# Splitting the constant-table load into separately signalled pieces placed among the first weight loads

A Trainium2 kernel in raw Bass, reviewed for correctness before it was run.

## The reference

~~~python
import jax, jax.numpy as jnp
from jax import lax
import numpy as np
D_MODEL = 1024
BATCH = 1
SEQ = 256
DEPTH = 2
HEAD_DIM = 64
A_HEADS = 8
A_KV_HEADS = 2
A_WIDTH = A_HEADS * HEAD_DIM
A_KV_WIDTH = A_KV_HEADS * HEAD_DIM
IDX_HEADS = 4
IDX_DIM = 64
IDX_SCALE = (IDX_HEADS * IDX_DIM) ** -0.5
TOPK_MAX = 256
POOL_WINDOWS = (2, 4, 8, 16)
POOL_GROUP = 128
POOL_WIDTH = POOL_GROUP * len(POOL_WINDOWS)
EVEN_MIX_WIDTH = A_WIDTH + POOL_WIDTH
EVEN_IN_COLS = A_WIDTH + 2 * A_KV_WIDTH + IDX_HEADS * IDX_DIM + IDX_DIM + IDX_HEADS + POOL_WIDTH
C_HEADS = 16
C_WIDTH = C_HEADS * HEAD_DIM
D_FF = -(-8 * D_MODEL // (3 * 256)) * 256
N_EVEN = (DEPTH + 1) // 2
N_ODD = DEPTH // 2
Q_BLOCK = 128
EPS = 1e-6
def rms_norm(x, g):
    x32 = x.astype(jnp.float32)
    y = x32 * lax.rsqrt(jnp.mean(x32 * x32, axis=-1, keepdims=True) + EPS)
    return (y * g.astype(jnp.float32)).astype(x.dtype)
def to_blocks(a):
    b, t = a.shape[:2]
    a = a.reshape((b, t // Q_BLOCK, Q_BLOCK) + a.shape[2:])
    return jnp.moveaxis(a, 1, 0)
def from_blocks(a):
    a = jnp.moveaxis(a, 0, 1)
    return a.reshape((a.shape[0], a.shape[1] * a.shape[2]) + a.shape[3:])
def dsa_attention(q, k, v, q_idx, k_idx, w_idx):
    b, t = q.shape[:2]
    n_sel = min(TOPK_MAX, t // 4)
    rep = A_HEADS // A_KV_HEADS
    key_pos = jnp.arange(t)
    gather = jax.vmap(lambda kv, ids: kv[ids])
    def block(args):
        qb, qib, wb, start = args
        q_pos = start + jnp.arange(Q_BLOCK)
        causal = key_pos[None, :] <= q_pos[:, None]
        rel = jax.nn.relu(jnp.einsum('bthd,bsd->bths', qib, k_idx).astype(jnp.float32))
        score = jnp.einsum('bths,bth->bts', rel, wb.astype(jnp.float32)) * IDX_SCALE
        score = jnp.where(causal[None], score, -jnp.inf)
        _, sel = lax.top_k(score, n_sel)
        k_sel = gather(k, sel)
        v_sel = gather(v, sel)
        valid = sel <= q_pos[None, :, None]
        qg = qb.reshape(b, Q_BLOCK, A_KV_HEADS, rep, HEAD_DIM)
        logits = jnp.einsum('btgrd,btkgd->btgrk', qg, k_sel).astype(jnp.float32) * (HEAD_DIM ** -0.5)
        logits = jnp.where(valid[:, :, None, None, :], logits, -jnp.inf)
        p = jax.nn.softmax(logits, axis=-1).astype(v.dtype)
        o = jnp.einsum('btgrk,btkgd->btgrd', p, v_sel)
        return o.reshape(b, Q_BLOCK, A_WIDTH)
    starts = jnp.arange(t // Q_BLOCK) * Q_BLOCK
    out = lax.map(block, (to_blocks(q), to_blocks(q_idx), to_blocks(w_idx), starts))
    return from_blocks(out)
def multiscale_pool(u, pool_w, pool_scale):
    b, t, _ = u.shape
    groups = u.astype(jnp.float32).reshape(b, t, len(POOL_WINDOWS), POOL_GROUP)
    c0 = jnp.pad(jnp.cumsum(groups, axis=1), ((0, 0), (1, 0), (0, 0), (0, 0)))
    pos = jnp.arange(1, t + 1, dtype=jnp.float32)
    outs = []
    for g, w in enumerate(POOL_WINDOWS):
        cg = c0[:, :, g]
        hi = cg[:, 1:]
        lo = jnp.pad(cg[:, :t + 1 - w], ((0, 0), (w - 1, 0), (0, 0)))
        count = jnp.minimum(pos, float(w))[None, :, None]
        outs.append((hi - lo) / count - groups[:, :, g])
    mixed = jnp.stack(outs, axis=2)
    y = jnp.einsum('btgc,gcd->btgd', mixed, pool_w.astype(jnp.float32))
    return (y.reshape(b, t, POOL_WIDTH) * pool_scale.astype(jnp.float32)).astype(u.dtype)
def stick_breaking_attention(q, k, v):
    b, t = q.shape[:2]
    key_pos = jnp.arange(t)
    def block(args):
        qb, start = args
        q_pos = start + jnp.arange(Q_BLOCK)
        strict = key_pos[None, :] < q_pos[:, None]
        z = jnp.einsum('bthd,bshd->bhts', qb, k).astype(jnp.float32) * (HEAD_DIM ** -0.5)
        brk = jnp.where(strict, jax.nn.softplus(z), 0.0)
        later = jnp.pad(brk[..., 1:], ((0, 0), (0, 0), (0, 0), (0, 1)))
        remain = lax.cumsum(later, axis=3, reverse=True)
        log_a = jax.nn.log_sigmoid(z) - remain
        a = jnp.where(strict, jnp.exp(log_a), 0.0).astype(v.dtype)
        o = jnp.einsum('bhts,bshd->bthd', a, v)
        return o.reshape(b, Q_BLOCK, C_WIDTH)
    starts = jnp.arange(t // Q_BLOCK) * Q_BLOCK
    out = lax.map(block, (to_blocks(q), starts))
    return from_blocks(out)
def even_mixer(h, w_in, w_out, q_g, k_g, pool_w, pool_scale):
    b, t, _ = h.shape
    proj = h @ w_in
    sizes = [A_WIDTH, A_KV_WIDTH, A_KV_WIDTH, IDX_HEADS * IDX_DIM, IDX_DIM, IDX_HEADS]
    offsets = np.cumsum(sizes).tolist()
    q, k, v, qi, ki, wi, u = jnp.split(proj, offsets, axis=-1)
    q = rms_norm(q.reshape(b, t, A_HEADS, HEAD_DIM), q_g)
    k = rms_norm(k.reshape(b, t, A_KV_HEADS, HEAD_DIM), k_g)
    v = v.reshape(b, t, A_KV_HEADS, HEAD_DIM)
    attn = dsa_attention(q, k, v, qi.reshape(b, t, IDX_HEADS, IDX_DIM), ki, wi)
    pooled = multiscale_pool(u, pool_w, pool_scale)
    return jnp.concatenate([attn, pooled], axis=-1) @ w_out
def odd_mixer(h, w_qkv, w_out):
    b, t, _ = h.shape
    q, k, v = jnp.split((h @ w_qkv).reshape(b, t, 3, C_HEADS, HEAD_DIM), 3, axis=2)
    o = stick_breaking_attention(q[:, :, 0], k[:, :, 0], v[:, :, 0])
    return o @ w_out
def swiglu(h, w1, w3, w2):
    return (jax.nn.silu(h @ w1) * (h @ w3)) @ w2
def first_inputs(seed: int = 0) -> dict:
    key = jax.random.key(seed)
    ks = jax.random.split(key, 16)
    f32 = jnp.float32
    def dense(k, shape):
        return jax.random.normal(k, shape, f32) * (shape[-2] ** -0.5)
    def gain(k, shape, s):
        return 1.0 + s * jax.random.normal(k, shape, f32)
    return {
        'x': jax.random.normal(ks[0], (BATCH, SEQ, D_MODEL), f32),
        'norm_mix_g': gain(ks[1], (DEPTH, D_MODEL), 0.05),
        'norm_ffn_g': gain(ks[2], (DEPTH, D_MODEL), 0.05),
        'ev_w_in': dense(ks[3], (N_EVEN, D_MODEL, EVEN_IN_COLS)),
        'ev_w_out': dense(ks[4], (N_EVEN, EVEN_MIX_WIDTH, D_MODEL)),
        'ev_q_norm_g': gain(ks[5], (N_EVEN, HEAD_DIM), 0.05),
        'ev_k_norm_g': gain(ks[6], (N_EVEN, HEAD_DIM), 0.05),
        'ev_pool_w': dense(ks[7], (N_EVEN, len(POOL_WINDOWS), POOL_GROUP, POOL_GROUP)),
        'ev_pool_scale': gain(ks[8], (N_EVEN, POOL_WIDTH), 0.1),
        'od_w_qkv': dense(ks[9], (N_ODD, D_MODEL, 3 * C_WIDTH)),
        'od_w_out': dense(ks[10], (N_ODD, C_WIDTH, D_MODEL)),
        'ffn_w1': dense(ks[11], (DEPTH, D_MODEL, D_FF)),
        'ffn_w3': dense(ks[12], (DEPTH, D_MODEL, D_FF)),
        'ffn_w2': dense(ks[13], (DEPTH, D_FF, D_MODEL)),
    }
def first_block(x, norm_mix_g, norm_ffn_g, ev_w_in, ev_w_out, ev_q_norm_g, ev_k_norm_g,
              ev_pool_w, ev_pool_scale, od_w_qkv, od_w_out, ffn_w1, ffn_w3, ffn_w2):
    for layer in range(DEPTH):
        i = layer // 2
        h = rms_norm(x, norm_mix_g[layer])
        if layer % 2 == 0:
            x = x + even_mixer(h, ev_w_in[i], ev_w_out[i], ev_q_norm_g[i], ev_k_norm_g[i],
                               ev_pool_w[i], ev_pool_scale[i])
        else:
            x = x + odd_mixer(h, od_w_qkv[i], od_w_out[i])
        h = rms_norm(x, norm_ffn_g[layer])
        x = x + swiglu(h, ffn_w1[layer], ffn_w3[layer], ffn_w2[layer])
    return x
DEPTH_2 = 1
RET_HEADS = 4
RET_DK = 128
RET_DV = 256
RET_CHUNK = 128
ROPE_BASE = 10000.0
MOBA_HEADS = 8
MOBA_DH = 64
MOBA_BLOCK = 256
MOBA_TOPK = 3
MOBA_QBLOCK = 64
FFN_HIDDEN = ((8 * D_MODEL + 3 * 256 - 1) // (3 * 256)) * 256
RET_QK = RET_HEADS * RET_DK
RET_V = RET_HEADS * RET_DV
MOBA_W = MOBA_HEADS * MOBA_DH
IN_SPLITS = (RET_QK, RET_QK, RET_V, RET_V, MOBA_W, MOBA_W, MOBA_W, D_MODEL, D_MODEL)
IN_COLS = sum(IN_SPLITS)
RMS_EPS = 1e-6
GN_EPS = 1e-5
NEG = -1e30
def rmsnorm(x, w):
    xf = x.astype(jnp.float32)
    y = xf * lax.rsqrt(jnp.mean(xf * xf, axis=-1, keepdims=True) + RMS_EPS)
    return (y * w.astype(jnp.float32)).astype(x.dtype)
def rotary(x, pos):
    half = x.shape[-1] // 2
    inv = ROPE_BASE ** (-jnp.arange(half, dtype=jnp.float32) / half)
    ang = pos.astype(jnp.float32)[:, None] * inv[None, :]
    cos = jnp.cos(ang)[None, :, None, :].astype(x.dtype)
    sin = jnp.sin(ang)[None, :, None, :].astype(x.dtype)
    x1, x2 = x[..., :half], x[..., half:]
    return jnp.concatenate([x1 * cos - x2 * sin, x2 * cos + x1 * sin], axis=-1)
def retention(q, k, v):
    B, S, H, _ = q.shape
    dv = v.shape[-1]
    C = RET_CHUNK
    NC = S // C
    dt = q.dtype
    def chunks(t):
        return t.reshape(B, NC, C, H, t.shape[-1]).transpose(0, 3, 1, 2, 4)
    qc, kc, vc = chunks(q), chunks(k), chunks(v)
    lg = jnp.log1p(-jnp.exp2(-5.0 - jnp.arange(H, dtype=jnp.float32)))
    idx = jnp.arange(C, dtype=jnp.float32)
    diff = idx[:, None] - idx[None, :]
    dmat = jnp.where(diff >= 0, jnp.exp(jnp.maximum(diff, 0.0)[None] * lg[:, None, None]), 0.0).astype(dt)
    xi = jnp.exp((idx + 1.0)[None, :] * lg[:, None]).astype(dt)
    zeta = jnp.exp((C - 1.0 - idx)[None, :] * lg[:, None]).astype(dt)
    g_chunk = jnp.exp(C * lg).astype(dt)
    scores = jnp.einsum('bhcnd,bhcmd->bhcnm', qc, kc) * dmat[None, :, None]
    o_inner = jnp.einsum('bhcnm,bhcme->bhcne', scores, vc)
    upd = jnp.einsum('bhcmd,bhcme->bhcde', kc * zeta[None, :, None, :, None], vc)
    upd = jnp.moveaxis(upd, 2, 0)
    def step(state, u):
        return g_chunk[None, :, None, None] * state + u, state
    _, r_prev = lax.scan(step, jnp.zeros_like(upd[0]), upd)
    r_prev = jnp.moveaxis(r_prev, 0, 2)
    o_cross = jnp.einsum('bhcnd,bhcde->bhcne', qc * xi[None, :, None, :, None], r_prev)
    o = (o_inner + o_cross).transpose(0, 2, 3, 1, 4).reshape(B, S, H, dv)
    of = o.astype(jnp.float32)
    mu = jnp.mean(of, axis=-1, keepdims=True)
    var = jnp.mean(jnp.square(of - mu), axis=-1, keepdims=True)
    o = ((of - mu) * lax.rsqrt(var + GN_EPS)).astype(dt)
    return o.reshape(B, S, H * dv)
def gather_blocks(blocks, sel):
    return jax.vmap(jax.vmap(lambda bl, ix: bl[ix]))(blocks, sel)
def moba_attention(q, k, v):
    B, S, H, dh = q.shape
    BLK, QB = MOBA_BLOCK, MOBA_QBLOCK
    sp = ((S + BLK - 1) // BLK) * BLK
    pad = ((0, 0), (0, sp - S), (0, 0), (0, 0))
    qh = jnp.pad(q, pad).transpose(0, 2, 1, 3)
    kh = jnp.pad(k, pad).transpose(0, 2, 1, 3)
    vh = jnp.pad(v, pad).transpose(0, 2, 1, 3)
    nb = sp // BLK
    kb = kh.reshape(B, H, nb, BLK, dh)
    vb = vh.reshape(B, H, nb, BLK, dh)
    kbar = jnp.mean(kb, axis=3)
    topk = min(MOBA_TOPK, nb)
    scale = dh ** -0.5
    n_qb = sp // QB
    def one_block(qi):
        start = qi * QB
        blk = start // BLK
        qb = lax.dynamic_slice_in_dim(qh, start, QB, axis=2)
        gate = jnp.einsum('bhqd,bhnd->bhqn', qb, kbar).astype(jnp.float32)
        gate = jnp.where(jnp.arange(nb)[None, None, None, :] < blk, gate, NEG)
        _, sel = lax.top_k(gate, topk)
        valid = sel < blk
        ks = gather_blocks(kb, sel)
        vs = gather_blocks(vb, sel)
        s_sel = jnp.einsum('bhqd,bhqkjd->bhqkj', qb, ks).astype(jnp.float32) * scale
        s_sel = jnp.where(valid[..., None], s_sel, NEG).reshape(B, H, QB, topk * BLK)
        k_own = lax.dynamic_index_in_dim(kb, blk, axis=2, keepdims=False)
        v_own = lax.dynamic_index_in_dim(vb, blk, axis=2, keepdims=False)
        s_own = jnp.einsum('bhqd,bhjd->bhqj', qb, k_own).astype(jnp.float32) * scale
        qpos = start + jnp.arange(QB)
        kpos = blk * BLK + jnp.arange(BLK)
        s_own = jnp.where(kpos[None, :] <= qpos[:, None], s_own, NEG)
        p = jax.nn.softmax(jnp.concatenate([s_sel, s_own], axis=-1), axis=-1)
        p_sel = p[..., :topk * BLK].reshape(B, H, QB, topk, BLK).astype(v.dtype)
        p_own = p[..., topk * BLK:].astype(v.dtype)
        return (jnp.einsum('bhqkj,bhqkjd->bhqd', p_sel, vs)
                + jnp.einsum('bhqj,bhjd->bhqd', p_own, v_own))
    out = lax.map(one_block, jnp.arange(n_qb))
    out = out.transpose(1, 0, 3, 2, 4).reshape(B, sp, H * dh)
    return out[:, :S]
def second_inputs(seed: int = 0) -> dict:
    key = jax.random.key(seed)
    ks = jax.random.split(key, 12)
    def w(k, shape, fan_in):
        return jax.random.normal(k, shape, jnp.float32) * fan_in ** -0.5
    def gain(k, shape):
        return 1.0 + 0.02 * jax.random.normal(k, shape, jnp.float32)
    return {
        "x": jax.random.normal(ks[0], (BATCH, SEQ, D_MODEL), jnp.float32),
        "norm1_w": gain(ks[1], (DEPTH_2, D_MODEL)),
        "w_in": w(ks[2], (DEPTH_2, D_MODEL, IN_COLS), D_MODEL),
        "q_norm_w": gain(ks[3], (DEPTH_2, MOBA_DH)),
        "k_norm_w": gain(ks[4], (DEPTH_2, MOBA_DH)),
        "w_ret_out": w(ks[5], (DEPTH_2, RET_V, D_MODEL), RET_V),
        "w_moba_out": w(ks[6], (DEPTH_2, MOBA_W, D_MODEL), MOBA_W),
        "w_o": w(ks[7], (DEPTH_2, D_MODEL, D_MODEL), D_MODEL),
        "norm2_w": gain(ks[8], (DEPTH_2, D_MODEL)),
        "w_ffn_gate": w(ks[9], (DEPTH_2, D_MODEL, FFN_HIDDEN), D_MODEL),
        "w_ffn_up": w(ks[10], (DEPTH_2, D_MODEL, FFN_HIDDEN), D_MODEL),
        "w_ffn_down": w(ks[11], (DEPTH_2, FFN_HIDDEN, D_MODEL), FFN_HIDDEN),
    }
def second_block(x, norm1_w, w_in, q_norm_w, k_norm_w, w_ret_out, w_moba_out, w_o,
              norm2_w, w_ffn_gate, w_ffn_up, w_ffn_down):
    B, S, _ = x.shape
    pos = jnp.arange(S)
    split_points = [int(v) for v in np.cumsum(IN_SPLITS)[:-1]]
    for l in range(DEPTH_2):
        h = rmsnorm(x, norm1_w[l])
        proj = h @ w_in[l]
        rq, rk, rv, rg, mq, mk, mv, ga, gb = jnp.split(proj, split_points, axis=-1)
        rq = rotary(rq.reshape(B, S, RET_HEADS, RET_DK), pos)
        rk = rotary(rk.reshape(B, S, RET_HEADS, RET_DK), pos) * (RET_DK ** -0.5)
        rv = rv.reshape(B, S, RET_HEADS, RET_DV)
        ret = jax.nn.silu(rg) * retention(rq, rk, rv)
        a = ret @ w_ret_out[l]
        mq = rmsnorm(mq.reshape(B, S, MOBA_HEADS, MOBA_DH), q_norm_w[l])
        mk = rmsnorm(mk.reshape(B, S, MOBA_HEADS, MOBA_DH), k_norm_w[l])
        mv = mv.reshape(B, S, MOBA_HEADS, MOBA_DH)
        b = moba_attention(mq, mk, mv) @ w_moba_out[l]
        mix = jax.nn.sigmoid(ga) * a + jax.nn.sigmoid(gb) * b
        x = x + mix @ w_o[l]
        h2 = rmsnorm(x, norm2_w[l])
        f = (jax.nn.silu(h2 @ w_ffn_gate[l]) * (h2 @ w_ffn_up[l])) @ w_ffn_down[l]
        x = x + f
    return x
def setup_inputs(seed=0):
    out = dict(first_inputs(seed))
    for name, value in second_inputs(seed + 1).items():
        if name != "x":
            out[name + "_2"] = value
    return out
def reference(
    x, norm_mix_g, norm_ffn_g, ev_w_in, ev_w_out, ev_q_norm_g, ev_k_norm_g, ev_pool_w,
    ev_pool_scale, od_w_qkv, od_w_out, ffn_w1, ffn_w3, ffn_w2, norm1_w_2, w_in_2, q_norm_w_2,
    k_norm_w_2, w_ret_out_2, w_moba_out_2, w_o_2, norm2_w_2, w_ffn_gate_2, w_ffn_up_2,
    w_ffn_down_2,
):
    x = first_block(
        x, norm_mix_g, norm_ffn_g, ev_w_in, ev_w_out, ev_q_norm_g, ev_k_norm_g, ev_pool_w,
        ev_pool_scale, od_w_qkv, od_w_out, ffn_w1, ffn_w3, ffn_w2,
    )
    return second_block(
        x, norm1_w_2, w_in_2, q_norm_w_2, k_norm_w_2, w_ret_out_2, w_moba_out_2, w_o_2,
        norm2_w_2, w_ffn_gate_2, w_ffn_up_2, w_ffn_down_2,
    )
_drawn_inputs = setup_inputs
def setup_inputs(seed=0):
    import zlib
    import numpy as np
    out = dict(_drawn_inputs(seed))
    spreads = {}
    factors = {'ev_q_norm_g': 5.926,
     'ev_k_norm_g': 5.84,
     'norm1_w_2': 6.104,
     'q_norm_w_2': 8.0,
     'k_norm_w_2': 8.0,
     'norm2_w_2': 5.477}
    for name, (base, spread) in spreads.items():
        noise = np.random.default_rng([zlib.crc32(name.encode()), seed]).standard_normal(out[name].shape)
        drawn = base * np.exp(spread * noise) if base else spread * noise
        out[name] = __import__('jax').numpy.asarray(drawn.astype(out[name].dtype))
    for name, factor in factors.items():
        out[name] = (out[name] * factor).astype(out[name].dtype)
    return out
~~~

## The kernel before

This version passed the check below.

Parts that the change does not touch are left out, as marked.

~~~python
from contextlib import ExitStack
import concourse.bass as bass
from concourse import mybir
import numpy as np
F32 = mybir.dt.float32
F32R = mybir.dt.float32r
ALU = mybir.AluOpType
ACT = mybir.ActivationFunctionType
AX_X = mybir.AxisListType.X
P = 128
SEQ = 256
NT = SEQ // P
D = 1024
KD = D // P
HD = 64
FF = 2816
FC = 256
FSTEPS = FF // FC
EPS = 1e-6
GN_EPS = 1e-5
N_SEL = 64
IDX_HEADS = 4
IDX_SCALE = (IDX_HEADS * HD) ** -0.5
QK_SCALE = HD ** -0.5
RET_HEADS = 4
RET_DV = 256
RET_SCALE = 128 ** -0.5
MASKED = -(2.0 ** 100)
TAKEN = -(2.0 ** 127)
TRI = P + SEQ
UNIT = 2048
RING = 3
SETS = SET_A, SET_B, SET_C = (0, 1), (2, 3), (4, 5)
TALL_MID, TALL_LOW = (2, 3, 4, 5), (0, 1, 2, 3)
TALL_ENDS, TALL_SPLIT = (6, 7, 0, 1), (0, 1, 4, 5)
XT_BANKS = ((6, 7), (2, 3))
E_LB, M_LB = (0, 1), (4, 5)
KW_BANK, KW_T_BANK = 4, 5
PT_BANK, PV_BANK = 6, 7
CONST_COLS = {}
# ... lines 41 to 45 left out
CONST_N = _at
# ... lines 47 to 75 left out
def program(nc, x, norm_mix_g, norm_ffn_g, ev_w_in, ev_w_out, ev_q_norm_g, ev_k_norm_g, ev_pool_w,
            ev_pool_scale, od_w_qkv, od_w_out, ffn_w1, ffn_w3, ffn_w2, norm1_w_2, w_in_2, q_norm_w_2,
            k_norm_w_2, w_ret_out_2, w_moba_out_2, w_o_2, norm2_w_2, w_ffn_gate_2, w_ffn_up_2,
            w_ffn_down_2, consts, out):
    def wide_src(w, c0, n, k0):
        return [(2 * j, n, w[(k0 + 2 * j) * P:(k0 + 2 * j + 2) * P, c0:c0 + n]) for j in range(2)]
    units = []
    def add_wide(w, c0, n=512):
        at = len(units)
        units.extend([wide_src(w, c0, n, 0), wide_src(w, c0, n, 4)])
# ... lines 86 to 96 left out
    KI_COLS = HD + IDX_HEADS
    U_KI = add_wide(w0, 1024, KI_COLS)
    U_KVQI = add_wide(w0, 512)
    U_POOL = add_wide(w0, 1024 + KI_COLS)
    U_Q = add_wide(w0, 0)
    U_EOUT = add_tall(ev_w_out[0], (2, 3, 0, 1))
    U_FFN = [add_ffn()]
    U_QKV = [add_wide(od_w_qkv[0], 1024 * part + 512 * half)
             for part, half in ((0, 0), (1, 0), (0, 1), (1, 1), (2, 0), (2, 1))]
    U_OOUT = add_tall(od_w_out[0], range(4))
# ... lines 107 to 110 left out
    U_MOBA = add_tall(w_moba_out_2[0], range(2))
    U_RET = add_tall(w_ret_out_2[0], range(4))
    U_WO = add_tall(w_o_2[0], range(4))
    U_FFN.append(add_ffn())
    N_UNITS = len(units)
    FFN_W = [(ffn_w1[0], ffn_w3[0], ffn_w2[0]), (ffn_w1[1], ffn_w3[1], ffn_w2[1]),
             (w_ffn_gate_2[0], w_ffn_up_2[0], w_ffn_down_2[0])]
    NORM_G = [norm_mix_g[0], norm_ffn_g[0], norm_mix_g[1], norm_ffn_g[1], norm1_w_2[0], None, norm2_w_2[0]]
    NORMS = [k for k in range(7) if NORM_G[k] is not None]
    FFN_NORM = (1, 3, 6)
    with ExitStack() as ctx:
        def sb(name, shape, dt=F32):
            return ctx.enter_context(nc.sbuf_tensor(name, shape, dt))
        def sem(name):
            return ctx.enter_context(nc.semaphore(name))
# ... lines 126 to 138 left out
        DECAY_AT = CONST_COLS["decay"][0]
# ... lines 140 to 146 left out
        psum = ctx.enter_context(nc.psum_tensor("psum", [P, 8, 512], F32))
# ... lines 148 to 162 left out
        q_gain = small[:, 188:190]
        pool_gain = small[:, 190:194]
        row_max = small[:, 194:198].rearrange("p (b t) -> p b t", t=NT)
        row_sum = small[:, 198:202].rearrange("p (b t) -> p b t", t=NT)
# ... lines 167 to 175 left out
        TALLS = {u: i + 1 for i, u in enumerate((U_EOUT, U_FFN[0], U_OOUT, U_FFN[1], U_MOBA, U_RET, U_WO, U_FFN[2]))}
# ... lines 177 to 191 left out
        SOFTMAX_END = take.at
# ... lines 193 to 216 left out
        A_RING = 4
        o_aT = take(A_RING * 2 * TRI).rearrange("p (b e n) -> p b e n", b=A_RING, e=2)
        take = Carve(SOFTMAX_END)
        m_sq = blocks(take(NT * 512), NT)
        m_tok = blocks(take(NT * 512), NT)
        gate_a = blocks(take(NT * D), NT)
        m_qT = gate_a[:, 0, :].rearrange("p (j t) -> p j t", j=4)
        m_kT = gate_a[:, 1, :].rearrange("p (j t) -> p j t", j=4)
        m_v = blocks(take(NT * 512), NT)
        gate_b = blocks(take(NT * D), NT)
        r_qT = gate_b[:, 0, :].rearrange("p (j t) -> p j t", j=4)
        r_kT = gate_b[:, 1, :].rearrange("p (j t) -> p j t", j=4)
        r_v = blocks(take(NT * D), NT)
        r_gate = blocks(take(NT * D), NT)
        r_tok = xn[:, :, :].rearrange("p t (b n) -> p b t n", b=2)
        r_half = m_sq
        r_a = blocks(take(RET_HEADS * TRI), RET_HEADS)
        r_o = xn
        ident_in, consts_in, decay_in = sem("ident_in"), sem("consts_in"), sem("decay_in")
        x_in = [sem(f"x_in{t}") for t in range(NT)]
        first_gain_in, gains_in = sem("first_gain_in"), sem("gains_in")
        small_in = sem("small_in")
        landed = [sem(f"landed{i}") for i in range(RING)]
        high_ready, low_ready, unit_used = sem("high_ready"), sem("low_ready"), sem("unit_used")
        masks_ready = sem("masks_ready")
        half_ready = sem("half_ready")
        q_gain_ready = sem("q_gain_ready")
        sumsq_ready, msq_ready, rstd_ready = sem("sumsq_ready"), sem("msq_ready"), sem("rstd_ready")
        xn_ready, xT_ready, xh_ready, xl_ready = sem("xn_ready"), sem("xT_ready"), sem("xh_ready"), sem("xl_ready")
        x_added = sem("x_added")
        wide_ready = [sem("wide_ready_a"), sem("wide_ready_b"), sem("wide_ready_c")]
        tall_part = sem("tall_part")
        silu_ready, hidden_ready = sem("silu_ready"), sem("hidden_ready")
        hiddenT_ready, gh_ready, gl_ready = sem("hiddenT_ready"), sem("gh_ready"), sem("gl_ready")
        head_sq, head_sum, head_ms_ready = sem("head_sq"), sem("head_sum"), sem("head_ms_ready")
        head_pow_ready, head_rs_ready, head_normed = sem("head_pow_ready"), sem("head_rs_ready"), sem("head_normed")
        headT_ready, headT_copied = sem("headT_ready"), sem("headT_copied")
# ... lines 254 to 274 left out
        stored = sem("stored")
        def bank(b, c0=0, c1=512):
            return psum[:, b, c0:c1]
        def slot_tile(ring, n, k, cols):
            return ring[:, n % RING, k * cols:(k + 1) * cols]
        wide_chunks = [(U_KVQI, 0, [(vqi_copied, 2), (head_normed, 2)]),
                       (U_POOL, 1, [(u_copied, 2)]), (U_Q, 0, [(head_normed, 4)])]
        wide_chunks += [(u, c % 2, [(qkv_copied, 2 * c + 2) if c < 4 else (v_copied, 2 * (c - 4) + 2)])
                        for c, u in enumerate(U_QKV)]
        P2_READS = [(head_normed, 6), (head_normed, 8), (mv_copied, 2), (roped, 2), (roped, 4), (rv_copied, 2),
                    (rv_copied, 4), (rg_ready, 2), (rg_ready, 4), (gates_ready, 2), (gates_ready, 4),
                    (gates_ready, 6), (gates_ready, 8)]
        wide_chunks += [(u, c % 2, [P2_READS[c]]) for c, u in enumerate(U_P2)]
        def reads_before(unit):
            s = chunk_set(unit)
# ... lines 290 to 293 left out
        def chunk_done(eng, unit, t):
            if t:
                eng.wait_ge(unit_used, unit + 2)
            else:
                s = chunk_set(unit)
                before = sum(1 for u, ss, _ in wide_chunks if ss == s and u < unit)
                steps = (FSTEPS - 1) * sum(1 for u in U_FFN if u < unit) if s == 0 else 0
                eng.wait_ge(wide_ready[s], before + steps + 1)
        def step_done(eng, f, c, t):
            if t:
                eng.wait_ge(unit_used, U_FFN[f] + (3 * c + 1 if c_late(c) else 2))
            else:
                ss = step_set(c)
                before = sum(1 for u, s, _ in wide_chunks if s == ss and u < U_FFN[f])
                eng.wait_ge(wide_ready[ss], before + ((FSTEPS - 1) * f + c if c_late(c) else f + 1))
        def step_set(c):
            return 0 if c_late(c) else 2
        def hidden_tile(first, last, c):
            return last[:, 0:2, :] if isinstance(c, int) and c == FSTEPS - 1 else first[:]
        def c_late(c):
            return not isinstance(c, int) or c > 0
        QK_T_BEFORE = {3: (0, 0), 5: (0, 1)}
        QK_T_MID = {7: (1, 0), 9: (1, 1)}
        QK_T_BANK = {(0, 0): 4, (0, 1): 6, (1, 0): 6, (1, 1): 6}
        Z_BEFORE = {6 + p: p for p in range(8)}
        A_T_BEFORE = {7 + p: p for p in range(8)}
        PV_MID = {10: (0, 1), 11: (2, 3), 12: (4, 5), 13: (6,), 14: (7,)}
        Z_BANK, A_T_BANK = 4, 6
# ... lines 322 to 325 left out
        def _(sp):
            def load(n):
                if n >= RING:
                    sp.wait_ge(low_ready, n - RING + 1)
                for k0, cols, src in units[n]:
                    rows = src.shape[0] // P
                    dst = raw[:, n % RING, k0 * cols:(k0 + rows) * cols].rearrange("p (k c) -> p k c", k=rows)
                    sp.dma_start(dst, src.rearrange("(k p) c -> p k c", p=P)).then_inc(landed[n % RING], 16)
            def load_up(f, n, c, k0, after):
                sp.wait_ge(low_ready, after)
                dst = raw[:, n % RING, :].rearrange("p (k c) -> p k c", k=4)
                for j in range(2):
                    src = FFN_W[f][j][k0 * P:(k0 + 4) * P, bass.ds(c * FC, FC)]
                    sp.dma_start(dst[:, :, j * FC:(j + 1) * FC], src.rearrange("(k p) c -> p k c", p=P)
                                 ).then_inc(landed[n % RING], 16)
            def load_down(f, n, c, after):
                sp.wait_ge(low_ready, after)
                for j in range(2):
                    sp.dma_start(raw[:, n % RING, j * D:(j + 1) * D], FFN_W[f][2][bass.ds(c * FC + j * P, P), :]
                                 ).then_inc(landed[n % RING], 16)
            def load_ffn(f):
                n0 = U_FFN[f]
                load_up(f, n0, 0, 0, n0 - RING + 1)
                load_up(f, n0 + 1, 0, 4, n0 + 1 - RING + 1)
                n = n0 + 2
                with sp.Fori(0, FSTEPS - 1) as i:
                    load_up(f, n, i + 1, 0, n - RING + 1 + 3 * i)
                    load_up(f, n + 1, i + 1, 4, n + 1 - RING + 1 + 3 * i)
                    load_down(f, n + 2, i, n + 2 - RING + 1 + 3 * i)
                n = n0 + 3 * FSTEPS - 1
                load_down(f, n, FSTEPS - 1, n - RING + 1)
            for t in range(NT):
                sp.dma_start(xs[:, t, :], x[0, t * P:(t + 1) * P, :]).then_inc(x_in[t], 16)
            early = RING + 2
            for n in range(early):
                load(n)
            sp.dma_start(cst[:, P:], consts[:, P:DECAY_AT]).then_inc(consts_in, 16)
            with nc.allow_non_contiguous_dma(reason="gains of a head: one element per partition"):
                for i, g in enumerate((ev_q_norm_g, ev_k_norm_g, q_norm_w_2, k_norm_w_2)):
                    for r in range(2):
                        sp.dma_start(head_gain[r * HD:(r + 1) * HD, i:i + 1],
                                     g[0].rearrange("(p o) -> p o", o=1)).then_inc(small_in, 16)
                sp.dma_start(pool_gain, ev_pool_scale[0].rearrange("(g p) -> p g", p=P)).then_inc(small_in, 16)
            sp.dma_start(poolw[:], ev_pool_w[0].rearrange("g c d -> c g d")).then_inc(small_in, 16)
            n = early
            while n < N_UNITS:
                if n in U_FFN:
                    load_ffn(U_FFN.index(n))
                    n += 3 * FSTEPS
                else:
                    load(n)
                    n += 1
            for t in range(NT):
                for h in range(2):
                    sp.wait_ge(x_added, 4 * 5 + 2 * t + h + 1)
                    sp.dma_start(out[0, t * P:(t + 1) * P, h * 512:(h + 1) * 512], xs[:, t, h * 512:(h + 1) * 512]).then_inc(stored, 16)
            sp.wait_ge(stored, 16 * 2 * NT)
        @block.gpsimd
        def _(pool):
            def load_gain(k, m):
                pool.wait_ge(xn_ready, 4 * k_before[m])
                pool.dma_start(gains[:], NORM_G[k].partition_broadcast(P)).then_inc(gains_in, 16)
            k_before = {m: NORMS[m - 1] + 1 for m in range(1, len(NORMS))}
            nc.gpsimd.memset(neg_half, -0.5).then_inc(half_ready, 1)
# ... lines 390 to 399 left out
            def head_rstd(events, n, k):
                for e in events:
                    pool.wait_ge(head_sum, e + 1)
                    nc.gpsimd.tensor_scalar(head_ms[:, e, 0:n], head_ss[:, e, 0:n], 1.0 / HD, EPS,
                                            ALU.mult, ALU.add).then_inc(head_ms_ready, 1)
                    pool.wait_ge(head_ms_ready, e + 1)
# ... lines 406 to 414 left out
            for e in (1, 2, 3, 4):
                row_rstd(e, e)
                if e == 1:
                    pool.wait_ge(pooled_ready, 1)
                    pool.dma_start(cst[:, CONST_COLS["bands"][0]:DECAY_AT], consts[:, DECAY_AT:]
                                   ).then_inc(decay_in, 16)
                load_gain(NORMS[e + 1], e + 1)
            head_rstd((4, 5, 6, 7), 8, 4)
# ... lines 423 to 431 left out
        def _(act):
            def split_high(n, i=0):
                if isinstance(i, int) and n + 3 * i >= N_UNITS:
                    return
                cols = sum(s.shape[0] // P * c for _, c, s in units[n]) if n < N_UNITS and units[n] else UNIT
                act.wait_ge(landed[n % RING], 32 * (n // RING + 1) + 32 * i)
                if n >= RING:
                    act.wait_ge(unit_used, n - RING + 1 + 3 * i)
                nc.scalar.activation(high[:, n % RING, 0:cols], raw[:, n % RING, 0:cols], ACT.Copy
                                     ).then_inc(high_ready, 1)
            def x_high(k, e, dst=xh, amid={}):
# ... lines 443 to 469 left out
            def headT_copy(event, dst, src, gain):
                act.wait_ge(headT_ready, event)
                nc.scalar.activation(dst, src, ACT.Copy, scale=gain).then_inc(headT_copied, 1)
            def copy_chunk(unit, t, dst, done, k, func=ACT.Copy):
                chunk_done(act, unit, t)
                scale = x_rstd(k, t)
                nc.scalar.activation(dst, bank(SETS[chunk_set(unit)][t]), func, scale=scale).then_inc(done, 1)
            def softmax_exp(a, h, lb):
                act.wait_ge(max_ready, 2 * (8 * a + h) + 2)
# ... lines 479 to 503 left out
            def ffn(f):
# ... lines 505 to 526 left out
                step(1, 0)
                with act.Fori(1, FSTEPS - 2) as i:
                    step(i + 1, i)
                step(FSTEPS - 1, FSTEPS - 2)
                hiddenT(FSTEPS - 1)
                split_high(n0 + 3 * FSTEPS + 1)
            act.dma_start(gains[:], NORM_G[0].partition_broadcast(P)).then_inc(first_gain_in, 16)
            act.dma_start(ident, consts[:, 0:P]).then_inc(ident_in, 16)
            x_high(0, None, amid={(0, 1): 0, (1, 0): 1})
            split_high(2)
# ... lines 537 to 540 left out
            split_high(3)
            act.wait_ge(ident_in, 16)
            nc.scalar.activation(identr[:], ident, ACT.Copy).then_inc(masks_ready, 1)
            split_high(4)
            act.wait_ge(rstd_ready, 2)
            for t in range(NT):
                act.wait_ge(kw_ready, 1)
                kw = bank(KW_T_BANK, t * P, t * P + KI_COLS)
                nc.scalar.activation(e_kk[:, t, :].rearrange("p (r d) -> p r d", r=2),
                                     kw[:, 0:HD].unsqueeze(1).to_broadcast([P, 2, HD]), ACT.Copy, scale=x_rstd(0, t)
                                     ).then_inc(ki_copied, 1)
                nc.scalar.activation(idx_w[:, t, :], kw[:, HD:KI_COLS], ACT.Copy, scale=x_rstd(0, t)
                                     ).then_inc(idx_w_copied, 1)
            split_high(5)
# ... lines 555 to 557 left out
            split_high(6)
            act.wait_ge(small_in, 16 * 10)
            headT_copy(1, e_kT, bank(6, 0, SEQ), head_gain[:, 1:2])
            split_high(7)
            for t in range(NT):
                act.wait_ge(idx_ready, t + 1)
                k = (t + 1) * P
                nc.scalar.activation(e_rel[:, t, :, 0:k].rearrange("p (j b) k -> p b j k", b=2),
                                     psum[:, 4 + 2 * t:6 + 2 * t, 0:2 * k].rearrange("p b (j k) -> p b j k", j=2),
                                     ACT.Relu, scale=IDX_SCALE).then_inc(rel_ready, 1)
            for t in range(NT):
                copy_chunk(U_POOL, t, e_u[:, t, :], u_copied, 0)
            split_high(8)
            act.wait_ge(pooled_ready, 1)
            nc.scalar.activation(e_pm.rearrange("p (b j) n -> p b (j n)", b=2), psum[:, 4:6, :], ACT.Copy).then_inc(pooled_copied, 1)
            split_high(9)
            for g in range(4):
                act.wait_ge(poolmix_ready, 1)
                nc.scalar.activation(mh[:, 4 + g, :], bank(6 + g // 2, (g % 2) * SEQ, (g % 2 + 1) * SEQ), ACT.Copy,
                                     scale=pool_gain[:, g:g + 1]).then_inc(poolmix_high, 1)
            head_squares(U_Q, (2, 3), 512, 0)
            split_high(10)
            act.wait_ge(consts_in, 16)
            nc.scalar.activation(causalr[:], causal, ACT.Copy).then_inc(masks_ready, 1)
            nc.scalar.activation(strictr[:], const("strict"), ACT.Copy).then_inc(masks_ready, 1)
            split_high(U_EOUT + 3)
            act.wait_ge(q_gain_ready, 1)
            for t in range(NT):
                headT_copy(2 + t, e_qT[:, :, t * P:(t + 1) * P], bank(6 + t).rearrange("p (j n) -> p j n", j=4),
                           q_gain[:, 0:1])
            softmax_start(0, E_LB)
            for h in range(8):
                softmax_past(0, h)
                softmax_next(0, h, E_LB)
            softmax_out(0, 3)
            split_high(U_EOUT + 4)
            split_high(U_EOUT + 5)
            x_high(1, 1)
            split_high(U_FFN[0] + 2)
            ffn(0)
            x_high(2, 2)
# ... lines 599 to 652 left out
            U = U_P2[0]
# ... lines 654 to 715 left out
        def _(dve):
            def split_low(n, i=0):
# ... lines 718 to 721 left out
                nc.vector.tensor_tensor(low[:, n % RING, 0:cols], raw[:, n % RING, 0:cols],
                                        high[:, n % RING, 0:cols].bitcast(F32), ALU.subtract).then_inc(low_ready, 1)
            def half(h):
                return slice(h * 512, (h + 1) * 512)
# ... lines 726 to 805 left out
            def ffn(f):
# ... lines 807 to 831 left out
                step(1, 0)
                with dve.Fori(1, FSTEPS - 2) as i:
                    step(i + 1, i)
                step(FSTEPS - 1, FSTEPS - 2)
# ... lines 836 to 842 left out
            for t in range(NT):
                dve.wait_ge(vqi_copied, t + 1)
                head_scale(t, bank(SET_A[t], 0, P).rearrange("p (h d) -> p h d", h=2),
                           e_kn[:, t, :].rearrange("p (h d) -> p h d", h=2),
                           head_rs[:, t, 0:2].unsqueeze(2).to_broadcast([P, 2, HD]))
            dve.wait_ge(kiT_ready, 1)
            nc.vector.tensor_copy(e_kiT, bank(4, 0, SEQ)).then_inc(kiT_copied, 1)
            dve.wait_ge(qiT_ready, 1)
            nc.vector.tensor_copy(e_qiT, bank(5).rearrange("p (j n) -> p j n", j=2)).then_inc(qiT_copied, 1)
            split_low(6)
            dve.wait_ge(small_in, 16 * 10)
            nc.vector.tensor_scalar(q_gain, head_gain[:, 0:4:2], QK_SCALE, None, ALU.mult).then_inc(q_gain_ready, 1)
            split_low(7)
            steps = 0
            def step(ins):
                nonlocal steps
                steps += 1
                ins.then_inc(topk_step, 1)
                dve.wait_ge(topk_step, steps)
            dve.wait_ge(idx_w_copied, 2)
            dve.wait_ge(consts_in, 16)
            def topk(t):
                k = (t + 1) * P
                return slice(t * P, t * P + k), causal[:, t * P:t * P + k], e_score[:, 0:k]
            def topk_scores(t):
                cols, mask, score = topk(t)
                dve.wait_ge(rel_ready, t + 1)
                for h in range(IDX_HEADS):
                    step(nc.vector.scalar_tensor_tensor(out=score, in0=e_rel[:, t, h, 0:(t + 1) * P], scalar=idx_w[:, t, h:h + 1],
                                                        in1=score if h else mask, op0=ALU.mult, op1=ALU.add))
            def topk_rounds(t, rounds):
                cols, mask, score = topk(t)
                for _ in range(rounds):
                    step(nc.vector.max(top8, score))
                    step(nc.vector.match_replace(score, top8, score, TAKEN))
            def topk_mask(t):
                cols, mask, score = topk(t)
                hit = e_hit[:, 0:(t + 1) * P]
                step(nc.vector.tensor_scalar(hit, score, TAKEN, -MASKED, ALU.is_equal, ALU.mult))
                nc.vector.scalar_tensor_tensor(out=selbias[:, cols], in0=hit, scalar=MASKED, in1=mask, op0=ALU.add, op1=ALU.add
                                               ).then_inc(sel_ready, 1)
            ROUNDS, EARLY_ROUNDS = N_SEL // 8, 4
# ... lines 885 to 890 left out
            for g in range(4):
                dve.wait_ge(poolmix_high, 2 * (g // 2) + 2)
                nc.vector.scalar_tensor_tensor(out=ml[:, 4 + g, :], in0=bank(6 + g // 2, (g % 2) * SEQ, (g % 2 + 1) * SEQ),
                                               scalar=pool_gain[:, g:g + 1], in1=mh[:, 4 + g, :].bitcast(F32),
                                               op0=ALU.mult, op1=ALU.subtract).then_inc(poolmix_low, 1)
            head_sums((2, 3), 8)
            split_low(9)
            for t in range(NT):
                head_scale(2 + t, bank(SET_A[t]).rearrange("p (g r d) -> p g r d", g=2, r=4),
                           e_qn[:, t, :].rearrange("p (r g d) -> p g r d", g=2, r=4),
                           head_rs[:, 2 + t, :].rearrange("p (g r) -> p g r", g=2).unsqueeze(3).to_broadcast([P, 2, 4, HD]))
            topk_rounds(1, ROUNDS - EARLY_ROUNDS)
            topk_mask(1)
            split_low(U_EOUT + 2)
            softmax_start(0, E_LB)
            for h in range(8):
                softmax_head(0, h, E_LB)
            split_low(U_EOUT + 3)
            softmax_out(0, 3)
            split_low(U_EOUT + 4)
            x_parts(1, residual(U_EOUT, U_FFN[0], TALL_MID), gained(1, 1), amid={(1, 1): U_EOUT + 5})
            split_low(U_FFN[0] + 2)
            add = ffn(0)
            x_parts(2, add, gained(2, 2), amid={(1, 1): U_QKV[0] + 1})
            split_low(U_QKV[0] + 2)
            def stick_weights(p):
# ... lines 917 to 921 left out
                for e in range(2):
                    for c0, c1 in ((0, P), (P, TRI)):
                        stay = o_stay[:, e, c0 + 1:c1][:, ::-1]
                        nc.vector.tensor_tensor_scan(o_later[:, e, c0:c1 - 1][:, ::-1], stay, stay, 1.0,
                                                     ALU.mult, ALU.min).then_inc(later_ready, 1)
                dve.wait_ge(later_ready, 4 * p + 4)
# ... lines 928 to 946 left out
            split_low(U_FFN[1] + 2)
            add = ffn(1)
            x_parts(4, add, gained(4, 4), amid={(1, 1): U_P2[0] + 1})
            split_low(U_P2[0] + 2)
            dve.wait_ge(rstd_ready, 10)
            gn_steps = 0
            U = U_P2[0]
            for j in range(2 * len(U_P2)):
                c, last = divmod(j, 2)
                if last and c < 2:
                    head_sums((4 + 2 * c, 5 + 2 * c), 8)
                if j == 6:
                    softmax_start(1, M_LB)
                if 7 <= j < 15:
                    softmax_head(1, j - 7, M_LB)
                if last and c in (3, 4):
                    unit = U_P2[c]
                    s = chunk_set(unit)
                    for t in range(NT):
                        chunk_done(dve, unit, t)
                        src = bank(SETS[s][t]).rearrange("p (h x d) -> p h x d", h=RET_HEADS, x=2)
                        dst = r_tok[:, t, c - 3, :].rearrange("p (h x d) -> p h x d", h=RET_HEADS, x=2)
                        tmp = r_half[:, t, :].rearrange("p (h x d) -> p h x d", h=RET_HEADS, x=2)
                        table = rope[:, t].rearrange("p c (x d) -> p c x d", x=2)
                        def spread(r, x):
                            return table[:, r, x, :].unsqueeze(1).to_broadcast([P, RET_HEADS, HD])
                        for x in range(2):
                            nc.vector.scalar_tensor_tensor(out=dst[:, :, x, :], in0=src[:, :, x, :], scalar=x_rstd(4, t), in1=spread(0, x),
                                                           op0=ALU.mult, op1=ALU.mult).then_inc(rope_step, 1)
                            nc.vector.scalar_tensor_tensor(out=tmp[:, :, x, :], in0=src[:, :, 1 - x, :], scalar=x_rstd(4, t), in1=spread(1, x),
                                                           op0=ALU.mult, op1=ALU.mult).then_inc(rope_step, 1)
                        dve.wait_ge(rope_step, 4 * (2 * (c - 3) + t + 1))
                        nc.vector.tensor_tensor(r_tok[:, t, c - 3, :], r_tok[:, t, c - 3, :], r_half[:, t, :], ALU.add).then_inc(roped, 1)
                if j == 15:
                    softmax_out(1, 3)
                split_low(U + j + 3)
                if last and c < 2:
                    for t in range(NT):
                        if c == 1:
                            dve.wait_ge(headT_ready, 4 + t + 1 - 1)
                        head_scale(4 + 2 * c + t, bank(SETS[c][t]).rearrange("p (h d) -> p h d", h=8),
                                   m_tok[:, t, :].rearrange("p (h d) -> p h d", h=8),
                                   head_rs[:, 4 + 2 * c + t, :].unsqueeze(2).to_broadcast([P, 8, HD]))
                if j == 18:
                    dve.wait_ge(decay_in, 16)
                    for h in range(RET_HEADS):
                        dve.wait_ge(rscore_ready, h + 1)
# ... lines 994 to 1050 left out
        def _(pe):
            def three_products(out, n, k, cols, sh, sl, c0, c1, start, stop):
                wh, wl = slot_tile(high, n, k, cols)[:, c0:c1], slot_tile(low, n, k, cols)[:, c0:c1]
                nc.tensor.matmul(out, sh, wh, start=start, stop=False, skip_group_check=True)
                nc.tensor.matmul(out, sh, wl, start=False, stop=False, skip_group_check=True)
                return nc.tensor.matmul(out, sl, wh, start=False, stop=stop, skip_group_check=True)
            def wait_x(k, t, q):
                pe.wait_ge(xl_ready, 4 * k + 2 * t + q + 1)
            def wide_unit(n, second, banks, cols, done, i=0, xk=None, mid=None):
                pe.wait_ge(low_ready, n + 1 + 3 * i)
                for t in range(NT):
# ... lines 1062 to 1068 left out
                    if second and t == 0:
                        ins.then_inc(done, 1)
                    if mid and t == 0:
                        mid()
# ... lines 1073 to 1079 left out
            def tall_unit(n, sh, sl, k0, banks, start, stop, i=0, mid=None, xk=None, late=None):
# ... lines 1081 to 1095 left out
                ins.then_inc(unit_used, 1)
            def transposes(dst_bank, srcs, done):
                for j, src in enumerate(srcs):
                    ins = nc.tensor.transpose(bank(dst_bank, j * P, (j + 1) * P), src, ident)
                ins.then_inc(done, 1)
            def xT(k, parts):
                for t, q in parts:
                    pe.wait_ge(xn_ready, 4 * k + 2 * t + q + 1)
                    transposes(XT_BANKS[t][q], [xn[:, t, (4 * q + j) * P:(4 * q + j + 1) * P] for j in range(4)], xT_ready)
            XT_LATE, XT_BEFORE, XT_MID = ((0, 0), (0, 1)), ((1, 0),), ((1, 1),)
# ... lines 1106 to 1132 left out
            def ffn(f, xk, late=None):
# ... lines 1134 to 1153 left out
                step(1, 0, True)
                with pe.Fori(1, FSTEPS - 2) as i:
                    step(i + 1, i, False)
                step(FSTEPS - 1, FSTEPS - 2, False, mid=lambda: hiddenT(FSTEPS - 1))
                down(n0 + 3 * FSTEPS - 1, FSTEPS - 1, False, True, late=late)
            pe.wait_ge(ident_in, 16)
            xT(0, XT_LATE + XT_BEFORE + XT_MID)
            def index_unit(second):
# ... lines 1162 to 1185 left out
                transposes(4, [e_kk[:, t, :] for t in range(NT)], kiT_ready)
                pe.wait_ge(vqi_copied, 2)
                transposes(5, [e_vqi[:, t, P + j * P:P + (j + 1) * P] for j in range(2) for t in range(NT)], qiT_ready)
            def index_scores():
                pe.wait_ge(kiT_copied, 1)
                pe.wait_ge(qiT_copied, 1)
                pe.wait_ge(headT_copied, 1)
                for t in range(NT):
                    k = (t + 1) * P
                    for h in range(IDX_HEADS):
                        rows = slice((h % 2) * HD, (h % 2 + 1) * HD)
                        ins = nc.tensor.matmul(bank(4 + 2 * t + h % 2, (h // 2) * k, (h // 2 + 1) * k),
                                               e_qiT[rows, h // 2, t * P:(t + 1) * P], e_kiT[rows, 0:k], start=True, stop=True,
                                               skip_group_check=True)
                    ins.then_inc(idx_ready, 1)
            def pooling():
                pe.wait_ge(u_copied, 2)
                pe.wait_ge(rel_ready, 1)
                pe.wait_ge(consts_in, 16)
                for g in range(4):
                    dst = bank(4 + g // 2, (g % 2) * SEQ, (g % 2 + 1) * SEQ)
                    c = slice(g * P, (g + 1) * P)
                    nc.tensor.matmul(dst, e_u[:, 0, c], bands[:, g, 0:SEQ], start=True, stop=False, skip_group_check=True)
                    ins = nc.tensor.matmul(dst[:, P:SEQ], e_u[:, 1, c], bands[:, g, SEQ:TRI], start=False, stop=True,
                                           skip_group_check=True)
                ins.then_inc(pooled_ready, 1)
            def pool_mix():
                pe.wait_ge(pooled_copied, 1)
                pe.wait_ge(rel_ready, 2)
                pe.wait_ge(small_in, 16 * 10)
                for g in range(4):
                    ins = nc.tensor.matmul(bank(6 + g // 2, (g % 2) * SEQ, (g % 2 + 1) * SEQ), poolw[:, g, :], e_pm[:, g, :],
                                           start=True, stop=True, skip_group_check=True)
                ins.then_inc(poolmix_ready, 1)
            def even_qT():
                for t in range(NT):
                    pe.wait_ge(head_normed, 3 + t)
                    transposes(6 + t, [e_qn[:, t, j * P:(j + 1) * P] for j in range(4)], headT_ready)
            wide(U_POOL, 0, mid=index_T)
            pe.wait_ge(head_normed, 2)
            transposes(6, [e_kn[:, t, :] for t in range(NT)], headT_ready)
            wide(U_POOL, 1, mid=index_scores)
            wide(U_Q, 0, mid=pooling)
            wide(U_Q, 1, mid=pool_mix)
            def even_logits(h):
                g, r = divmod(h, 4)
                rows = slice(g * HD, (g + 1) * HD)
                softmax_logits(0, h, E_LB, e_qT[rows, r, :], e_kT[rows, :], selbias)
            def first_logits():
# ... lines 1235 to 1239 left out
            pe.wait_ge(poolmix_low, 4)
            tall_unit(U_EOUT, mh, ml, 4, TALL_MID, True, False)
            even_qT()
            tall_unit(U_EOUT + 1, mh, ml, 6, TALL_MID, False, False, mid=first_logits)
            def even_pv(h):
                softmax_pv(0, h, lambda b: e_vqi[:, b, (h // 4) * HD:(h // 4 + 1) * HD])
            for h in range(7):
                if h + 2 < 8:
# ... lines 1248 to 1255 left out
            pe.wait_ge(pv_low, 2)
            tall_unit(U_EOUT + 2, mh, ml, 0, TALL_MID, False, False, mid=last_head)
            pe.wait_ge(pv_low, 4)
            tall_unit(U_EOUT + 3, mh, ml, 2, TALL_MID, False, True, late=lambda: xT(1, XT_LATE))
            ffn(0, 1, late=lambda: xT(2, XT_LATE))
            xT(2, XT_BEFORE)
# ... lines 1262 to 1265 left out
            def stick_z(p):
# ... lines 1267 to 1270 left out
                if p:
                    pe.wait_ge(beta_ready, p)
                done = sum(len(ps) for u, ps in PV_MID.items() if u < 6 + p)
                if done:
                    pe.wait_ge(sbv_low, done)
                for e in range(2):
                    rows = slice(e * HD, (e + 1) * HD)
# ... lines 1278 to 1284 left out
            def stick_aT(p):
# ... lines 1286 to 1295 left out
                if done:
                    pe.wait_ge(sbv_low, done)
                for e in range(2):
                    for j in range(3):
# ... lines 1300 to 1409 left out
_INS = ['x', 'norm_mix_g', 'norm_ffn_g', 'ev_w_in', 'ev_w_out', 'ev_q_norm_g', 'ev_k_norm_g', 'ev_pool_w',
# ... lines 1411 to 1413 left out
def kernel(**inputs):
# ... lines 1415 to 1418 left out
    for name in _INS:
        a = np.ascontiguousarray(inputs[name])
        arrays[f"in_{name}"] = a
        args.append(nc.dram_tensor(f"in_{name}", a.shape, mybir.dt.from_np(a.dtype), kind="ExternalInput").ap())
    arrays["consts"] = constants()
    args.append(nc.dram_tensor("consts", (P, CONST_N), F32, kind="ExternalInput").ap())
    args.append(nc.dram_tensor("out", (1, SEQ, D), F32, kind="ExternalOutput").ap())
# ... lines 1426 to 1429 left out
~~~

## The change

The one transfer of all early constants, signalled by `consts_in`, becomes three: the causal and strict masks, the pooling bands, and the rotary table. Each piece has its own semaphore. The pieces, and the small gains and pooling weights, are issued on the SP queue between the weight units, all but the rotary table close to when they are first needed, so weight units 5 to 7 do not queue behind the rotary table, which is used much later. Each consumer now waits only for the piece it reads.

~~~diff
--- before.py
+++ after.py
@@ -231,9 +231,10 @@
         r_tok = xn[:, :, :].rearrange("p t (b n) -> p b t n", b=2)
         r_half = m_sq
         r_a = blocks(take(RET_HEADS * TRI), RET_HEADS)
         r_o = xn
-        ident_in, consts_in, decay_in = sem("ident_in"), sem("consts_in"), sem("decay_in")
+        ident_in, masks_in, bands_in, rope_in = sem("ident_in"), sem("masks_in"), sem("bands_in"), sem("rope_in")
+        decay_in = sem("decay_in")
         x_in = [sem(f"x_in{t}") for t in range(NT)]
         first_gain_in, gains_in = sem("first_gain_in"), sem("gains_in")
         small_in = sem("small_in")
         landed = [sem(f"landed{i}") for i in range(RING)]
@@ -355,19 +356,29 @@
                 n = n0 + 3 * FSTEPS - 1
                 load_down(f, n, FSTEPS - 1, n - RING + 1)
             for t in range(NT):
                 sp.dma_start(xs[:, t, :], x[0, t * P:(t + 1) * P, :]).then_inc(x_in[t], 16)
-            early = RING + 2
+            def load_consts(first, last, done):
+                c0, c1 = CONST_COLS[first][0], sum(CONST_COLS[last])
+                sp.dma_start(cst[:, c0:c1], consts[:, c0:c1]).then_inc(done, 16)
+            def load_small():
+                with nc.allow_non_contiguous_dma(reason="gains of a head: one element per partition"):
+                    for i, g in enumerate((ev_q_norm_g, ev_k_norm_g, q_norm_w_2, k_norm_w_2)):
+                        for r in range(2):
+                            sp.dma_start(head_gain[r * HD:(r + 1) * HD, i:i + 1],
+                                         g[0].rearrange("(p o) -> p o", o=1)).then_inc(small_in, 16)
+                    sp.dma_start(pool_gain, ev_pool_scale[0].rearrange("(g p) -> p g", p=P)).then_inc(small_in, 16)
+                sp.dma_start(poolw[:], ev_pool_w[0].rearrange("g c d -> c g d")).then_inc(small_in, 16)
+            early = U_EOUT
             for n in range(early):
                 load(n)
-            sp.dma_start(cst[:, P:], consts[:, P:DECAY_AT]).then_inc(consts_in, 16)
-            with nc.allow_non_contiguous_dma(reason="gains of a head: one element per partition"):
-                for i, g in enumerate((ev_q_norm_g, ev_k_norm_g, q_norm_w_2, k_norm_w_2)):
-                    for r in range(2):
-                        sp.dma_start(head_gain[r * HD:(r + 1) * HD, i:i + 1],
-                                     g[0].rearrange("(p o) -> p o", o=1)).then_inc(small_in, 16)
-                sp.dma_start(pool_gain, ev_pool_scale[0].rearrange("(g p) -> p g", p=P)).then_inc(small_in, 16)
-            sp.dma_start(poolw[:], ev_pool_w[0].rearrange("g c d -> c g d")).then_inc(small_in, 16)
+                if n == U_POOL:
+                    load_small()
+                    load_consts("causal", "strict", masks_in)
+                if n == U_Q:
+                    load_consts("bands", "bands", bands_in)
+                if n == U_Q + 1:
+                    load_consts("rope", "rope", rope_in)
             n = early
             while n < N_UNITS:
                 if n in U_FFN:
                     load_ffn(U_FFN.index(n))
@@ -576,9 +587,9 @@
                 nc.scalar.activation(mh[:, 4 + g, :], bank(6 + g // 2, (g % 2) * SEQ, (g % 2 + 1) * SEQ), ACT.Copy,
                                      scale=pool_gain[:, g:g + 1]).then_inc(poolmix_high, 1)
             head_squares(U_Q, (2, 3), 512, 0)
             split_high(10)
-            act.wait_ge(consts_in, 16)
+            act.wait_ge(masks_in, 16)
             nc.scalar.activation(causalr[:], causal, ACT.Copy).then_inc(masks_ready, 1)
             nc.scalar.activation(strictr[:], const("strict"), ACT.Copy).then_inc(masks_ready, 1)
             split_high(U_EOUT + 3)
             act.wait_ge(q_gain_ready, 1)
@@ -859,9 +870,9 @@
                 steps += 1
                 ins.then_inc(topk_step, 1)
                 dve.wait_ge(topk_step, steps)
             dve.wait_ge(idx_w_copied, 2)
-            dve.wait_ge(consts_in, 16)
+            dve.wait_ge(masks_in, 16)
             def topk(t):
                 k = (t + 1) * P
                 return slice(t * P, t * P + k), causal[:, t * P:t * P + k], e_score[:, 0:k]
             def topk_scores(t):
@@ -961,8 +972,9 @@
                     softmax_head(1, j - 7, M_LB)
                 if last and c in (3, 4):
                     unit = U_P2[c]
                     s = chunk_set(unit)
+                    dve.wait_ge(rope_in, 16)
                     for t in range(NT):
                         chunk_done(dve, unit, t)
                         src = bank(SETS[s][t]).rearrange("p (h x d) -> p h x d", h=RET_HEADS, x=2)
                         dst = r_tok[:, t, c - 3, :].rearrange("p (h x d) -> p h x d", h=RET_HEADS, x=2)
@@ -1200,9 +1212,9 @@
                     ins.then_inc(idx_ready, 1)
             def pooling():
                 pe.wait_ge(u_copied, 2)
                 pe.wait_ge(rel_ready, 1)
-                pe.wait_ge(consts_in, 16)
+                pe.wait_ge(bands_in, 16)
                 for g in range(4):
                     dst = bank(4 + g // 2, (g % 2) * SEQ, (g % 2 + 1) * SEQ)
                     c = slice(g * P, (g + 1) * P)
                     nc.tensor.matmul(dst, e_u[:, 0, c], bands[:, g, 0:SEQ], start=True, stop=False, skip_group_check=True)
~~~

## The check

The check is the build for the chip, then a run in the instruction-level simulator with its race detector on. The run must end, and the outputs must be finite and agree with the reference within bounds. The ways it can end:

A. it passes
B. a data race: two accesses to the same memory (SBUF, PSUM or DRAM) that nothing orders, a PSUM bank conflict among them
C. a semaphore race: a wait that different increments can meet, or an increment or clear that is not ordered with a wait and can change what the wait sees
D. deadlock or hang: instructions wait on each other for ever, whether the build finds the cycle, the simulator stops, or the run times out
E. NaN or inf turns up in an output or on the way
F. wrong values: finite, but they differ from the reference by more than the check allows
G. a read of memory that was never written or still holds another tile's data, or an access out of bounds
H. the build refuses the kernel: no space, an operand or instruction that the hardware rules do not allow, or a check of the builder such as low-precision accumulation
I. the chip stops the program with an error

## The review, before the run

**Position in the SP stream, the main deadlock risk.** Each wide projection adds two units, so `U_KI` is 0, `U_KVQI` 2, `U_POOL` 4, `U_Q` 6 and `U_EOUT` 8. This agrees with `split_high(10)` being followed by `split_high(U_EOUT + 3)`. The old `early` was 5 and the new one is 8. The `while` loop continues from 8, so every unit is still loaded once and in order.

- Small tensors and masks follow `load(4)`, which needs `low_ready` >= 2. This is the same point as before, with small first.
- Bands follow `load(6)`, which needs `low_ready` >= 4, the splits of units 0 to 3. PE first needs bands in `wide(U_Q, 0, mid=pooling)`, during unit 6. No split of units 0 to 3 depends on that.
- Rope follows `load(7)`, which needs `low_ready` >= 5. Split 4 needs `unit_used` >= 2, meaning the KI units are done. It does not need pooling.
- ACT and DVE wait for `small_in` around split 6, and DVE waits for `masks_in` after split 7. Both transfers are issued before `load(5)`, so no cycle closes.

**Semaphore counts.** Each of `masks_in`, `bands_in` and `rope_in` gets one DMA of 16 and is waited at 16. `small_in` still gets 8 + 1 + 1 = 10 DMAs against `16 * 10`. The rope wait runs at c = 3 and c = 4 with the same threshold, which is harmless. `landed` is untouched. The change adds two semaphores, and the visible declarations leave room for them.

**Readers of each piece.**
- Masks: DVE top-k reads `causal` after `dve.wait_ge(masks_in, 16)`. ACT casts `causal` and `const("strict")` after its own wait. Later users of `causalr` and `strictr` have `masks_ready`.
- Bands: PE reads them only in `pooling`, after `pe.wait_ge(bands_in, 16)`.
- Rope: DVE reads it at j = 7 and j = 9, after the new wait ahead of the `t` loop.
- Ident: still loaded by ACT under `ident_in`, and no new piece names it.

**Overwrite by the decay table.** GpSimd loads decay into `cst[:, CONST_COLS["bands"][0]:DECAY_AT]` after `pooled_ready`. The chain is bands DMA, `bands_in`, PE matmuls, `pooled_ready`, decay DMA, so both the write-write and the read-write pairs are ordered.

Rope now lands later and is read after decay can have landed, so the two must be disjoint. Decay holds four heads of `TRI` columns and bands four groups of `TRI`, 1536 each, so the overlay is exactly the bands. The old kernel also read rope after this overlay could have landed. Rope therefore cannot lie inside it.

**Column ranges, the least trusted place.** `c0, c1 = CONST_COLS[first][0], sum(CONST_COLS[last])` is right only if an entry is (start, width). It also needs causal and strict to be in that order with rope not between them, and the three pieces to cover everything read between `P` and `DECAY_AT`. The table's definition is not shown.

The visible named users are causal, strict, rope and bands, and all are covered. A running `_at` that ends as `CONST_N` fits a start-and-width entry. An unlisted constant would be read unwritten; rope between the masks would be written twice without order. Nothing visible suggests either.

**Transfers.** Source and destination slices have identical columns and contiguous rows, across 128 partitions. The narrow gain loads stay inside `allow_non_contiguous_dma`. The `poolw` load stays outside it, as before.

**Lost transitive ordering.** `consts_in` used to cover the whole table for ACT, DVE and PE. Each of those engines now waits for the piece it visibly reads, and no visible read still leans on the wider signal.

**Numerics.** The same bytes reach the same addresses and no arithmetic changes.

Chances: A 93%, B 2%, C 1%, D 1%, E 0.5%, F 0.5%, G 1%, H 1%, I 0%.

Forecast: A.

## The result

The version passed the check.

## Why

The change alters when constants are loaded and which semaphore announces them. It passes because every visible reader waits for the piece it reads, and no piece is issued behind something that needs it.

**Issue order on SP.** Wide projections take two units each, so `U_KI` is 0, `U_KVQI` 2, `U_POOL` 4, `U_Q` 6 and `U_EOUT` 8. `load(n)` waits for `low_ready` >= n - 2.
- Small tensors and masks follow `load(4)`, gated at 2.
- Bands follow `load(6)`, gated at 4.
- Rope follows `load(7)`, gated at 5.

The first reader of the bands is `pooling`, which runs inside `wide(U_Q, 0, mid=pooling)`, that is in unit 6. Splits 0 to 3 do not depend on it. Split 4 needs `unit_used` >= 2, which the two KI units supply. No cycle closes.

Raising `early` is essential. Had it stayed `RING + 2`, which is 5, the loop would have ended at n = 4. The branches for `U_Q` and `U_Q + 1` would never have fired, and PE would have waited for ever at `pe.wait_ge(bands_in, 16)` (not run).

**One semaphore per piece.** `masks_in`, `bands_in` and `rope_in` each receive one increment of 16 and are waited at 16. `small_in` still gets 8 + 1 + 1 = 10 transfers against `16 * 10`. One shared semaphore waited at 16 would not by itself have shown which piece had landed: the Trainium skill's page on DMA bandwidth and descriptors says increments from two transfers in flight can together meet such a wait early.

**Rope.** DVE used to be covered by its `consts_in` wait before top-k. That wait is now only for the masks, so `dve.wait_ge(rope_in, 16)` ahead of the rotary loop is new. Without it DVE would read `rope` with no visible wait on the transfer's own semaphore (not run). The wait is met at j = 7 and j = 9 with one threshold, and the value never falls, so the second is immediate.

**The decay overlay.** GpSimd writes decay into `cst[:, CONST_COLS["bands"][0]:DECAY_AT]` after `pool.wait_ge(pooled_ready, 1)`. The chain is bands transfer, `bands_in`, PE matmuls, `pooled_ready`, decay transfer. It orders both the write after write and the write after read. Had `pooling` waited for `masks_in`, no wait on `bands_in` would have ordered the bands transfer before the PE matmuls or before the decay transfer; the matmuls' reads would still have come before decay through `pooled_ready` (not run).

Rope is read after decay can have landed and must lie outside it. In the printed code the earlier version read rope at j = 7 and had DVE wait for `decay_in` at j = 18, and it passed with the race detector on. An overlap would have had DVE read decay's values as rope there too.

**Column ranges.** `sum(CONST_COLS[last])` is an end column only if an entry holds start and width. `causal` to `strict` must also be one run without rope in it. The definition is not printed. The pass, with unwritten memory filled with NaN and the detector on, fits that reading and speaks against a gap or a double write.

The evidence does not settle the exact layout of the table, whether some constant lies outside the three pieces unused, or whether the new placement saves time.

## On a chip

The skill's DMA page says the full count of 16 means all data of a transfer has landed, so the waits on the three new semaphores should also hold on a chip. Whether the rearranged transfers make the early phase faster there is shown by nothing above. The change touches no matmul flags or PSUM placement in the printed code, so it adds no new question about state carried in PSUM.

## The review in hindsight

The forecast was right. The deciding step was to turn the unit names into numbers and compare each transfer's `low_ready` gate with the first reader: "Bands follow `load(6)`, which needs `low_ready` >= 4, the splits of units 0 to 3." That ruled out a cycle through the SP queue. Following the decay overlay through `bands_in` and `pooled_ready` closed the main race.

Its argument on rope had two legs. The width leg, "1536 each", takes decay's size from its expected use rather than from a printed definition, so it is an inference. The second leg, that the earlier version already read rope after the overlay could have landed, does not need that size and is the stronger one.

It named the column ranges as the least trusted place and said the table's definition was not printed. That was a fair mark of what remained open, and the pass agrees with its reading.

## What to carry to other kernels

When one transfer with one semaphore is split, list every reader the old wait covered, including those far downstream on the same engine, and give each a wait on the piece it now reads. Give each piece in flight that a reader waits for alone its own semaphore, since the skill's DMA page says counts of two transfers can mix and that completion is not first-in first-out per issuing engine. When a load moves later in a queue, work out its gate in numbers against the first reader, and check that the loop which issues it really reaches that trip. Then recheck any buffer laid over the same columns.
